# A change to a kernel

A Trainium2 kernel in Tile. Each change is traced through the code before it is run; then its result is given, and at the end why.

## The inputs

From the reference program:

~~~python
D_MODEL = 1024
BATCH = 1
SEQ = 1024
DEPTH = 1
NSA_HEADS = 8
NSA_KV_GROUPS = 2
NSA_HPG = NSA_HEADS // NSA_KV_GROUPS
NSA_HEAD_DIM = 64
N_NSA_BRANCH = 3
CMP_LEN = 32
CMP_STRIDE = 16
CMP_HIDDEN = 128
SLC_LEN = 64
SLC_TOPK = 16
WINDOW = 512
Q_BLOCK = 128
FORCE_SCORE = 1.0e4
GLA_HEADS = 4
GLA_DK = 64
GLA_DV = 128
GLA_GATE_RANK = 16
GLA_GATE_TAU = 16.0
GLA_CHUNK = 64
ROPE_THETA = 500000.0
ROPE_DIM = NSA_HEAD_DIM // 4
D_FF = (8 * D_MODEL + 3 * 256 - 1) // (3 * 256) * 256
EPS = 1e-6
NEG_INF = -1e30
NSA_Q_COLS = NSA_HEADS * NSA_HEAD_DIM
NSA_KV_COLS = N_NSA_BRANCH * 2 * NSA_KV_GROUPS * NSA_HEAD_DIM
NSA_GATE_COLS = NSA_HEADS * N_NSA_BRANCH
GLA_QK_COLS = GLA_HEADS * GLA_DK
GLA_V_COLS = GLA_HEADS * GLA_DV
MERGE_COLS = 2 * D_MODEL
IN_COLS = NSA_Q_COLS + NSA_KV_COLS + NSA_GATE_COLS + 2 * GLA_QK_COLS + 2 * GLA_V_COLS + GLA_GATE_RANK + MERGE_COLS
kernel_name = 'hybrid_nsa_gla_gated_merge_block'
_drawn_inputs = setup_inputs
def setup_inputs(seed: int = 0) -> dict:
    key = jax.random.key(seed)
    ks = jax.random.split(key, 20)
    L = DEPTH
    def nrm(k, shape, scale):
        return jax.random.normal(k, shape, jnp.float32) * scale
    flat_blk = CMP_LEN * NSA_HEAD_DIM
    return {
        'x': nrm(ks[0], (BATCH, SEQ, D_MODEL), 1.0),
        'norm_mix': 1.0 + nrm(ks[1], (L, D_MODEL), 0.02),
        'w_in': nrm(ks[2], (L, D_MODEL, IN_COLS), D_MODEL ** -0.5),
        'cmp_pe_k': nrm(ks[3], (L, CMP_LEN, NSA_HEAD_DIM), 0.1),
        'cmp_pe_v': nrm(ks[4], (L, CMP_LEN, NSA_HEAD_DIM), 0.1),
        'cmp_k_w1': nrm(ks[5], (L, flat_blk, CMP_HIDDEN), flat_blk ** -0.5),
        'cmp_k_w2': nrm(ks[6], (L, CMP_HIDDEN, NSA_HEAD_DIM), CMP_HIDDEN ** -0.5),
        'cmp_v_w1': nrm(ks[7], (L, flat_blk, CMP_HIDDEN), flat_blk ** -0.5),
        'cmp_v_w2': nrm(ks[8], (L, CMP_HIDDEN, NSA_HEAD_DIM), CMP_HIDDEN ** -0.5),
        'gla_gate_w2': nrm(ks[9], (L, GLA_GATE_RANK, GLA_QK_COLS), GLA_GATE_RANK ** -0.5),
        'gla_gate_b': nrm(ks[10], (L, GLA_QK_COLS), 0.1),
        'gla_norm': 1.0 + nrm(ks[11], (L, GLA_DV), 0.02),
        'w_up_nsa': nrm(ks[12], (L, NSA_Q_COLS, D_MODEL), NSA_Q_COLS ** -0.5),
        'w_up_gla': nrm(ks[13], (L, GLA_V_COLS, D_MODEL), GLA_V_COLS ** -0.5),
        'w_out': nrm(ks[14], (L, D_MODEL, D_MODEL), D_MODEL ** -0.5),
        'norm_ffn': 1.0 + nrm(ks[15], (L, D_MODEL), 0.02),
        'w_ffn_gate': nrm(ks[16], (L, D_MODEL, D_FF), D_MODEL ** -0.5),
        'w_ffn_up': nrm(ks[17], (L, D_MODEL, D_FF), D_MODEL ** -0.5),
        'w_ffn_down': nrm(ks[18], (L, D_FF, D_MODEL), D_FF ** -0.5),
        'norm_final': 1.0 + nrm(ks[19], (D_MODEL,), 0.02),
    }
def setup_inputs(seed=0):
    import zlib
    import numpy as np
    out = dict(_drawn_inputs(seed))
    spreads = {}
    factors = {'norm_mix': 3.578,
     'cmp_pe_k': 8.0,
     'cmp_pe_v': 20.92,
     'gla_gate_b': 3.536,
     'gla_norm': 7.603,
     'norm_ffn': 11.771,
     'norm_final': 8.021}
    for name, (base, spread) in spreads.items():
        noise = np.random.default_rng([zlib.crc32(name.encode()), seed]).standard_normal(out[name].shape)
        drawn = base * np.exp(spread * noise) if base else spread * noise
        out[name] = jnp.asarray(drawn.astype(out[name].dtype))
    for name, factor in factors.items():
        out[name] = (out[name] * factor).astype(out[name].dtype)
    return out
~~~

## The kernel

This version passes the check below. Parts that the changes do not touch are left out, as marked.

~~~python
from collections import deque
from contextlib import ExitStack
import numpy as np
import concourse.bass as bass
import concourse.tile as tile
from concourse import mybir
from concourse._compat import with_exitstack
F32 = mybir.dt.float32
F32R = mybir.dt.float32r
BF = mybir.dt.bfloat16
U8 = mybir.dt.uint8
AF = mybir.ActivationFunctionType
OP = mybir.AluOpType
AX = mybir.AxisListType.X
T, D, DFF = 1024, 1024, 2816
NK, NB, NF, NM = D // 128, T // 128, DFF // 128, D // 128
# ... lines 17 to 24 left out
NP, MH = NF // 2, NM // 2
# ... lines 26 to 58 left out
class Fill:
# ... lines 60 to 71 left out
    def cost(self):
        return sum(c for c, _ in self.q)
# ... lines 74 to 79 left out
NBIG, NMID, NSMALL = 16, 10, 8
NU, FINE = 4, 3
class Plan:
    def __init__(self, brs, fill, unit):
        self.fill, self.unit = fill, unit
        self.t, self.free = 0.0, dict(A=0.0, D=0.0, P=0.0)
# ... lines 86 to 93 left out
        for b in brs:
            if (b.g, b.i) != seen:
                seen = (b.g, b.i)
                self.prep.append((*seen, len(self.scores)))
            for fn, n in b.scores():
                self.scores.append((b, fn, n))
            b.ready = None
            ts = b.turns()
            for k, (fn, n) in enumerate(ts):
                self.turns.append((b, fn, n, k == len(ts) - 1))
# ... lines 104 to 108 left out
    def prepare(self):
        u = self.prep.popleft()[:2]
        self.unit(*u)
        t = self.on("D", self.t, 404.0)
        t = self.on("P", t, 2061.0)
        t = self.on("D", t, 808.0)
        self.known[u] = self.on("P", t, 2748.0)
# ... lines 116 to 122 left out
        held = 0 if b.br == 0 else 1
# ... lines 124 to 126 left out
    def score(self):
# ... lines 128 to 138 left out
        t = self.on("D", self.t, 65 + 1.041 * w * m)
        t = self.on("A", max(t, pf), m * (237 + 0.833 * w))
        self.s.append(t + LAT)
        self.s.sort()
        t = self.on("D", t, 150.0)
        t = max(self.on("D", t, 130 + 0.52 * w if b.br else 330.0), self.on("A", t, 187 + 0.833 * w) if b.br and n == 2 else 0.0)
# ... lines 145 to 153 left out
    def turn(self):
        b, fn, n, last = self.turns.popleft()
        later = fn()
# ... lines 157 to 159 left out
        t = self.on("D", t, 68 + 267.0 * n)
        self.tb.append(t + LAT)
        self.tb.sort()
        self.pend.append((t + LAT, later, n, b, last))
        if last and b.br:
            self.p += [self.t + LAT] * (1 if b.nkb <= PAIR else 2)
    def value_at(self):
        if not self.pend:
            return None
        t, _, _, b, _ = self.pend[0]
        return max(t, self.o) if b.br == 0 and b.j == 0 else t
    def value(self):
        _, later, n, b, last = self.pend.popleft()
        later()
        self.t += 218.0 * n if b.br else 436.0
        if last and b.br == 2 and b.j == 1:
            t = self.on("A", self.t, 478.0)
            t = self.on("D", t, 670.0)
            self.o = t + LAT
    def run(self):
        ops = dict(T=(self.turn_at, self.turn), S=(self.score_at, self.score), P=(self.value_at, self.value))
        while self.scores or self.turns or self.pend:
            at = {k: ops[k][0]() for k in ops}
            now = [k for k in ops if at[k] is not None and at[k] <= self.t]
            if now:
                ops[now[0]][1]()
                continue
            nxt = min((v, k) for k, v in at.items() if v is not None)
            if self.fill.q and self.d <= self.t and nxt[0] > self.t + WAIT:
                cost, fn = self.fill.q.popleft()
                self.t += cost
                said = fn()
                if said == "pause":
                    self.d = self.on("A", self.t, 478.0) + LAT
                elif said in ("part", "load"):
                    self.d = self.t + (LOADED if said == "load" else LOADED / 2)
                    self.on("A", self.t + 2500.0, 1040.0)
                continue
            self.t = nxt[0] if not self.fill.q or nxt[0] <= self.t + WAIT else min(nxt[0], self.d)
@with_exitstack
def layer_kernel(ctx, tc, a, outT):
    nc = tc.nc
# ... lines 202 to 211 stand in the diff
            banks["open"].close()
        banks["open"] = ExitStack()
        banks["pool"] = banks["open"].enter_context(
            tc.tile_pool(name=nm, bufs=1, space=bass.MemoryType.PSUM, reuse_waits="tile"))
        banks["tags"] = tags
    def bank(tag, n=512):
        return banks["pool"].tile([128, n], F32, name=tag, bufs=banks["tags"][tag])
    ctx.callback(lambda: banks["open"].close())
    ctx.enter_context(tc.manual_schedule(engines={mybir.EngineType.PE}))
    def ps_s():
        return bank("s", 1024)
    def ps_t():
        return bank("t")
    def ps_o():
        return bank("o")
    def ps_d():
        return bank("d")
    def ps_m():
        return bank("m")
    psum("pp1", m=2, t=4, o=1, d=1)
    def big(nm, dt=F32, shape=(1024,)):
        return sb.tile([128, *shape], dt, name=nm, tag="c", bufs=NBIG)
    def prob(nm, dt=F32, shape=(1024,)):
        return sb.tile([128, *shape], dt, name=nm, tag="p", bufs=4)
    def row(nm, dt=F32, shape=(1024,)):
        return rows.tile([128, *shape], dt, name=nm, tag="h", bufs=2 * NK)
    def mid(nm, dt=F32, shape=(512,)):
        return cur["pool"].tile([128, *shape], dt, name=nm, tag=cur["tag"], bufs=cur["bufs"])
    def small(nm, dt=F32, shape=(256,)):
        return sb.tile([128, *shape], dt, name=nm, tag="e", bufs=NSMALL)
    def tiny(nm, n, bufs=2):
        return sb.tile([128, n], F32, name=nm, bufs=bufs)
    def f(ap):
        return ap.bitcast(F32)
    def hs(hf):
        return slice(512 * hf, 512 * (hf + 1))
# ... lines 248 to 257 left out
    cmb = mcst.tile([128, NB, 64], BF, name="cmb")
    lev = mcst.tile([128, NLV, 64], U8, name="lev")
    gains = cst.tile([128, 3, NK], F32, name="gains")
    ggain = mcst.tile([128, 1], F32, name="ggain")
    eps = cst.tile([128, 1], F32, name="eps")
    w2b = mcst.tile([17, 256], F32, name="w2b")
    def load_consts():
        load(ident, a["consts"][:, CI:CI + 128])
        load(tri, a["consts"][:, CTRI:CTRI + 128])
        load(cmul, a["consts"][:, CMUL:CMUL + 64])
        load(ggain, a["gla_norm"])
        load(w2b, a["gla_w2b"])
        V.tensor_copy(identb, ident)
        t = big("cst1")
        load(t[:, :768], a["consts"][:, CMD:CMD + 768])
        V.tensor_copy(mdb, t[:, 0:128])
        V.tensor_copy(meb, t[:, 128:256])
        V.tensor_copy(cmb.rearrange("p b n -> p (b n)"), t[:, 256:768])
        t = big("cst2")
        load(t[:, :64 * NLV], a["consts"][:, CLEV:CLEV + 64 * NLV])
# ... lines 278 to 292 stand in the diff
        PE.matmul(ps, wh, xh, start=first, stop=False)
        PE.matmul(ps, wh, xl, start=False, stop=False)
        PE.matmul(ps, wl, xh, start=False, stop=last)
    def dense(jobs, two=True, per=1, ready=None):
        w, out = dict(ready or {}), []
        def load(n, o):
            if n < len(jobs) and o < jobs[n][0].shape[1] and (n, o) not in w:
                w[n, o] = half_weights(jobs[n][0], o)
        def at(n):
            def getw(k):
                wh, wl = w[n, k // 4 * 4]
                return wh[:, k % 4, :], wl[:, k % 4, :]
            return getw
        out += [(0.0, lambda: load(0, 0)), (0.0, lambda: load(0, 4))]
        for n in range(len(jobs)):
            items = jobs[n][1](at(n))
            cut = (len(items) // 2 if two else 0) + 4 * per
            out.append((0.0, lambda n=n: load(n + 1, 0)))
            out += items[:cut]
            out.append((0.0, lambda n=n: load(n + 1, 4)))
            out += items[cut:]
        return out
    def products(getw, bank, xh, xl, w0, evac, fine=False):
        st, out, n = {}, [], len(xh)
        def at(k, i):
            if k + i == 0:
                st["p"] = bank()
            wh, wl = getw(w0 + k)
            w, x = ((wh, xh[k]), (wh, xl[k]), (wl, xh[k]))[i]
            PE.matmul(st["p"], w, x, start=k + i == 0, stop=k == n - 1 and i == 2)
            if k == n - 1 and i == 2:
                evac(st["p"])
                return "pause"
        for k in range(n):
            if fine:
                out += [(216.0, lambda k=k, i=i: at(k, i)) for i in range(3)]
            else:
                out.append((648.0, lambda k=k: [at(k, i) for i in range(3)][2]))
        return out
    def rms_sums(parts, st):
        for i, blocks in enumerate(parts):
            for b, blk in enumerate(blocks):
                PE.matmul(st[:, b:b + 1], blk, ones[:, 0:1], start=i + b == 0,
                          stop=i == len(parts) - 1 and b == len(blocks) - 1)
    def rms_root(st, n, denom, r, tmp=None):
        v, q = [t[:, :n] for t in tmp or (tiny("nv", 32), tiny("nq", 32))]
        S.activation(q, st[:, :n], AF.Ln, scale=1.0 / denom, bias=eps)
        V.tensor_scalar(v, st[:, :n], -0.5 / denom, -0.5 * EPS, op0=OP.mult, op1=OP.add)
        S.activation(q, q, AF.Exp, scale=-0.5)
        V.tensor_mul(v, v, q)
        V.tensor_mul(v, v, q)
        V.scalar_tensor_tensor(r, v, 1.5, q, op0=OP.add, op1=OP.mult)
    def diagonals(r):
        n, part, out = r.shape[1], r, []
        for i in range(2):
            q = sb.tile([128, 4], F32R, name="rq", bufs=4)[:, :n]
            V.tensor_copy(q, part)
            dg = mid("dg", F32R, (4, 128))[:, :n, :]
            V.tensor_tensor(dg, ident[:, None, :].to_broadcast([128, n, 128]),
                            f(q)[:, :, None].to_broadcast([128, n, 128]), OP.mult)
            out.append(dg.rearrange("p a b -> p (a b)"))
# ... lines 354 to 363 left out
        S.activation(out, z, AF.Abs)
        S.activation(out, out, AF.Exp, scale=-1.0)
        S.activation(out, out, AF.Ln, bias=1.0)
        V.scalar_tensor_tensor(out, z, 0.0, out, op0=OP.min, op1=OP.subtract)
    V.memset(ones, 1.0)
    V.memset(eps, EPS)
    V.tensor_copy(onesr, ones)
    log_exp()
    warm = prob("warm", BF)[:, :512]
    V.memset(warm, 0.0)
    wp = ps_d()
    for i in range(9):
        PE.matmul(wp, warm[:, 0:128], warm, start=i == 0, stop=i == 8)
    hh, hl, w0 = [], [], []
    rbc = cst.tile([128, 1024], F32, name="rbc")
    rtok = mcst.tile([128, NB], F32, name="rtok")
    ssq = big("ssq")
    def load(dst, src):
        tc.keep_in_program_order(SP.dma_start(dst, src))
# ... lines 383 to 389 stand in the diff
            load(xf[:, hs(0)], a["xT"][:, k, hs(0)])
            if k == 0:
                load(gains, a["gains"])
            load(wf, a["w_s"][:, k, :])
            load(xf[:, hs(1)], a["xT"][:, k, hs(1)])
            for hf in range(2):
                x, hi = xf[:, hs(hf)], th[:, hs(hf)]
                S.activation(hi, x, AF.Copy, scale=gains[:, 0, k:k + 1])
                if hf == 0:
                    S.activation(wh, wf, AF.Copy)
                V.scalar_tensor_tensor(tl[:, hs(hf)], x, gains[:, 0, k:k + 1], f(hi), op0=OP.mult, op1=OP.subtract)
                if hf == 0:
                    (P if k > 1 else V).tensor_tensor(wl, wf, f(wh), OP.subtract)
        w0.append((wh, wl))
        if k == 0:
            S.activation(ssq, xf, AF.Square)
        else:
            S.activation(xf, xf, AF.Square)
            if k < NK - 1:
                P.tensor_add(ssq, ssq, xf)
        hh.append(th)
        hl.append(tl)
# ... lines 412 to 414 left out
    qg = [big(f"qg{i}", shape=(2, 512)) for i in range(2)]
    kg = [big(f"kg{i}", shape=(2, 512)) for i in range(2)]
    def scaled(dst, ps, hf, s=None):
        if s is None:
            V.tensor_mul(dst, ps, rbc[:, hs(hf)])
        else:
            V.scalar_tensor_tensor(dst, ps, s, rbc[:, hs(hf)], op0=OP.mult, op1=OP.mult)
    V.tensor_add(ssq, ssq, xf)
    ssh, ssl = big("ssh", F32R), big("ssl", F32R)
    for hf in range(2):
        S.activation(ssh[:, hs(hf)], ssq[:, hs(hf)], AF.Copy)
        V.tensor_tensor(ssl[:, hs(hf)], ssq[:, hs(hf)], f(ssh[:, hs(hf)]), OP.subtract)
    acc = [ps_m(), ps_m(), ps_t(), ps_t(), ps_t(), ps_t()]
    dst = [x[hf][:, i, :] for x, i in ((qg, 0), (qg, 1), (kg, 0)) for hf in range(2)]
    for k in range(NK):
        wh, wl = w0[k]
        for hf in range(2):
            if k == NK - 1 and hf == 1:
                for h, sp in enumerate((ps_o(), ps_d())):
                    PE.matmul(sp, onesr, ssh[:, hs(h)], start=True, stop=False)
                    PE.matmul(sp, onesr, ssl[:, hs(h)], start=False, stop=True)
                    rms_root(sp, 512, float(D), rbc[:, hs(h)], [mid("nv"), mid("nq")])
            for m in range(3):
                three(acc[2 * m + hf], wh[:, bs(m)], wl[:, bs(m)], hhf[hf][k], hlf[hf][k], k == 0, k == NK - 1)
    for n in range(6):
        hf = n % 2
# ... lines 441 to 445 left out
    def root_turned():
        ps = ps_o()
        for b in range(NB):
            PE.matmul(ps[:, b:b + 1], rbc[0:1, bs(b)], ones[0:1, 0:1], start=True, stop=True)
        V.tensor_copy(rtok, ps[:, :NB])
    def proj(evac, bank=ps_m, fine=False):
# ... lines 452 to 462 left out
    def token_proj(src, ncol, per, evac, after={}):
        parts = []
        for k in range(NK):
            if k % per == 0:
                wh, wl = big("th", F32R), big("tl", F32R)
            o = (k % per) * ncol
            part(src[:, k, :], wh[:, o:o + ncol], wl[:, o:o + ncol], wf=mid("wt") if ncol > NA else None)
            parts.append((wh[:, o:o + ncol], wl[:, o:o + ncol]))
        for b in range(NB):
            ps = ps_t()[:, :ncol]
            for k, (wh, wl) in enumerate(parts):
                PE.matmul(ps, hh[k][:, bs(b)], wh, start=k == 0, stop=False)
                PE.matmul(ps, hh[k][:, bs(b)], wl, start=False, stop=False)
                PE.matmul(ps, hl[k][:, bs(b)], wh, start=False, stop=k == NK - 1)
# ... lines 477 to 479 left out
    vs = [big(f"vs{i}", F32R, (2, 4, 128)) for i in range(4)]
# ... lines 481 to 488 left out
        V.scalar_tensor_tensor(lo, src, rt, f(hi), op0=OP.mult, op1=OP.subtract)
    vgd = dr.tile([NB, 128, 512], F32, name="vgd")
    def evac_b(ps, b, rt):
        t = mid("vt")
        S.activation(t, ps, AF.Copy, scale=rt)
        SP.dma_start(vgd[b], t)
    token_proj(a["w_b"], 512, 2, evac_b)
    lsg = [None] * 4
    lrT = [small("lrT") for _ in range(4)]
    for t in lrT:
        P.memset(t[0:32, :], 1.0)
# ... lines 500 to 504 left out
    def decay(p):
        z = mid("z")
        lsg[p] = mid("lsg", shape=(2, 256))
# ... lines 508 to 512 left out
    st = [[mcst.tile([128, 256], F32, name=f"st{i}{j}") for j in range(2)] for i in range(2)]
    for i in range(2):
        for j in range(2):
            P.memset(st[i][j], 0.0)
    obd = dr.tile([128, GH, T], F32, name="obd")
    ob2 = dr.tile([128, GH, T], F32, name="ob2")
    CH = {}
    XQ = [[prob("xq", shape=(4, 2, 2, 64)) for _ in range(2)] for _ in range(2)]
    for i in range(2):
        for g in range(2):
            P.memset(XQ[i][g], 0.0)
    def gla_prep(c):
# ... lines 525 to 532 left out
        d["v"] = mid("vc")
        SP.dma_start(d["v"], vgd[c])
        xx = d["x"] = [big("xx", shape=(4, 2, 128)), big("xx", shape=(4, 2, 128))]
# ... lines 536 to 538 left out
        for g, n in ((0, 4), (1, NLV - 4)):
            for i in range(4 * g, 4 * g + n):
                h = LEVELS[i]
                v = lv(cum, h)
                P.tensor_tensor(lv(xx[g][:, i - 4 * g], h), v,
# ... lines 544 to 546 left out
            for i in range(4 * g, 4 * g + n):
# ... lines 548 to 553 left out
                P.tensor_tensor(x[:, :, :, :h], x[:, :, :, :h], lv(d["k"], h)[:, :, :, :h], OP.mult)
# ... lines 555 to 564 left out
        d["at"] = mid("at", shape=(2, 2, 128))
# ... lines 566 to 574 left out
            V.tensor_mul(d["at"][:, :, o, :], ps[:, :256].rearrange("p (j t) -> p j t", j=2),
                         ident[:, None, :].to_broadcast([128, 2, 128]))
# ... lines 577 to 587 left out
    def gla_out(c):
        d = CH[c]
        po = ps_d()
        for hd in range(GH):
            j, o = hd // 2, hd % 2
            if c:
                PE.matmul(po[:, bs(hd)], st[c % 2][j][:, bs(o)], d["cum"][:, j, :], start=True, stop=False)
            PE.matmul(po[:, bs(hd)], d["v"][:, bs(hd)], d["at"][:, j, o, :], start=not c, stop=True)
        ot = mid("ot", shape=(GH, 128))
        S.activation(ot.rearrange("p h t -> p (h t)"), po, AF.Copy)
        SP.dma_start(obd[:, :, bs(c)], ot)
# ... lines 599 to 606 left out
    def gla_state(c):
# ... lines 608 to 612 left out
        for j in range(2):
            for o in range(2):
                r = slice(64 * o, 64 * o + 64)
                V.scalar_tensor_tensor(st[(c + 1) % 2][j][r, bs(o)], st[c % 2][j][r, bs(o)], d["ls"][r, j:j + 1],
                                       ps[r, 256 * j + 128 * o:256 * j + 128 * (o + 1)], op0=OP.mult, op1=OP.add)
    after = {2: [lambda: turn_rank(0)], 3: [lambda: decay(0)], 4: [lambda: turn_rank(1)],
             5: [lambda: decay(1), lambda: gla_prep(0)]}
# ... lines 620 to 622 left out
    V.tensor_scalar(gate, gate, 1.0, None, op0=OP.add)
# ... lines 624 to 653 left out
    P.memset(kc, 0.0)
    vc = [[mcst.tile([128, 128], F32R, name=f"vc{g}{o}") for o in range(2)] for g in range(NG)]
    def compress_job(kv):
        d = {}
        def evac(p, hf):
            if hf == 0:
                d["s"] = [big("kst") for _ in range(NG)]
                d["w1"] = [big("w1", shape=(8, 128)) for _ in range(2)]
                for i in range(2):
                    SP.dma_start(d["w1"][i], a["cmp_w1"][kv][:, 8 * i:8 * i + 8, :])
                d["w2"], d["pe"] = small("w2"), tiny("pe", 16)
                SP.dma_start(d["w2"][:, :128], a["cmp_w2"][kv])
                SP.dma_start(d["pe"], a["cmp_pe"][kv])
            for g in range(NG):
                r = slice(64 * g, 64 * g + 64)
                t, bc = d["s"][g], rbc[r, hs(hf)]
                V.tensor_mul(t[0:64, hs(hf)], p[r, :], bc)
                if hf == 0:
                    V.tensor_mul(t[64:128, 0:511], p[r, 1:512], rbc[r, 1:512])
                else:
                    V.tensor_mul(t[64:128, 511:1023], p[r, :], bc)
            if hf == 0:
                b = d["b"] = mid("pb")[:, :128]
# ... lines 677 to 680 left out
        def hidden(g):
            def fn():
                if g == 0:
                    d["ph"] = ps_m()
# ... lines 685 to 697 left out
        def turned():
            ps = ps_m()
# ... lines 700 to 702 left out
            P.memset(hd, 0.0)
            S.activation(hd[:, :128].rearrange("p (g n) -> p g n", g=NG)[:, :, 0:63],
                         ps[:, :128].rearrange("p (g n) -> p g n", g=NG)[:, :, 0:63], AF.Copy)
        def second():
            ps = ps_m()
# ... lines 708 to 728 left out
    def key_job(br):
        def evac(p, hf):
            if hf == 0:
                ks[br] = [big(f"ks{br}{g}", F32R) for g in range(NG)]
            rc, rs = mid("rc"), mid("rs")
            SP.dma_start(rc, a["rope"][:, 0, hs(hf)])
            SP.dma_start(rs, a["rope"][:, 1, hs(hf)])
            kt, sw = mid("krt"), mid("ksw")
# ... lines 737 to 747 left out
    zd = dr.tile([20, 128, T], F32, name="zd")
    def gate_job(j, bank=ps_m, fine=False):
        def evac(p, hf):
            t = mid("zt")
            if j < 4:
                e = mid("ze")
                V.tensor_mul(t, p, rbc[:, hs(hf)])
                log_sigmoid(e, t)
                S.activation(e, e, AF.Exp)
                P.tensor_tensor(t, t, e, OP.mult)
            else:
                S.activation(t, p, AF.Copy)
                P.tensor_tensor(t, t, rbc[:, hs(hf)], OP.mult)
            SP.dma_start(zd[j, :, hs(hf)], t)
        return a["w_t"][12 + j], proj(evac, bank, fine)
    j0, h0, t0, s0 = compress_job(0)
    j1, h1, t1, s1 = compress_job(1)
    w1, w2 = dense([j1]), dense([key_job(0)])
    fill.add(dense([j0]) + w1[:7] + h0 + w1[7:16] + t0 + w1[16:] + s0 + w2[:7] + h1 + w2[7:16] + t1 + w2[16:] + s1
# ... lines 767 to 771 left out
    qr = [[big(f"qr{g}{h}", shape=(2, 512)) for h in range(2)] for g in range(NG)]
# ... lines 773 to 775 left out
    def squares(h, hf):
        tz, sq = prob("tz", shape=(2, 512)), mid("sq")
        SP.dma_start(tz[:, 0, :], obd[:, h, hs(hf)])
        SP.dma_start(tz[:, 1, :], zd[h, :, hs(hf)])
        qh, ql = mid("qh", F32R), mid("ql", F32R)
        S.activation(sq, tz[:, 0, :], AF.Square)
        S.activation(qh, sq, AF.Copy)
        P.tensor_tensor(ql, sq, f(qh), OP.subtract)
# ... lines 784 to 786 left out
    for n, (h, hf) in enumerate(pieces):
        if n + 1 < len(pieces):
            ahead.append(squares(*pieces[n + 1]))
# ... lines 790 to 794 left out
        nv, nq = mid("nv"), mid("nq")
        rms_root(ps, 512, float(GDV), nq, [nv, nq])
        t = tz[:, 0, :]
        V.scalar_tensor_tensor(t, t, ggain, nq, op0=OP.mult, op1=OP.mult)
        V.tensor_mul(t, t, tz[:, 1, :])
        SP.dma_start(ob2[:, h, hs(hf)], t)
# ... lines 801 to 809 left out
    def unit(g, i):
# ... lines 811 to 813 left out
        SP.dma_start(rp, a["rope"][:, :, bs(i)])
# ... lines 815 to 817 left out
        P.tensor_mul(qa, qt, rp[:, 0:1, :].to_broadcast([128, 2, 128]))
        P.tensor_mul(qb, qb, rp[:, 1:2, :].to_broadcast([128, 2, 128]))
        P.tensor_add(qa, qa, qb)
        both = big("qs", F32R, (2, 2, 2, 128))
        qs = d["qs"] = [both[:, 0], both[:, 1]]
        for par in range(2):
# ... lines 824 to 826 left out
            P.tensor_tensor(qs[par][r, 1], qa[r], f(qs[par][r, 0]), OP.subtract)
            P.tensor_tensor(qs[par][o, 1], qa[r], f(qs[par][r, 0]), OP.subtract)
        d["gt"] = gate[:, i, 12 * g:12 * g + 12].rearrange("p (h b) -> p b h", b=3)
    class Branch:
# ... lines 831 to 914 left out
        def turned(self, pt, c):
            th, tl = mid("pth", F32R), mid("ptl", F32R)
# ... lines 917 to 919 left out
        def cmp_turn(self):
# ... lines 921 to 924 left out
            def later():
                d["o"] = ps_o()
                po = d["o"].rearrange("p (j h q) -> p j h q", j=2, h=2)
                for t in parts:
                    for par in range(2):
                        PE.matmul(po[:, :, par, :], vc[self.g][par], t[:, 0:256].rearrange("p (j q) -> p j q", j=2),
                                  start=t is parts[0] and par == 0, stop=False)
            return later
        def turn(self, kb, n):
# ... lines 934 to 938 left out
            def later():
                last = self.br == 2 and kb + n == self.nkb and self.j == 1
                po = d["o"][:, 256 * self.j:256 * (self.j + 1)]
                for t in parts:
                    for b in range(n):
                        k = self.k0 + kb + b
                        PE.matmul(po, vs[k // 2][:, k % 2, 2 * (self.br - 1) + self.g, :], t[:, 256 * b:256 * (b + 1)],
                                  start=False, stop=last and t is parts[1] and b == n - 1)
                if last:
                    self.finish()
            return later
        def finish(self):
# ... lines 951 to 953 left out
            if oa[g][hf] is None:
                oa[g][hf] = big("oa", shape=(2, 512))
            fo = mid("fo")
# ... lines 957 to 964 left out
    ud = dr.tile([NM, 128, T], F32, name="ud")
    obh, obl = [], []
    def up_job(m):
        def make(getw):
            def evac(p, hf):
                t = mid("zt")
                S.activation(t, p, AF.Copy)
                SP.dma_start(ud[m, :, hs(hf)], t)
# ... lines 973 to 979 left out
    def load_ob(n):
        hf = n // 2
        for h in (2 * (n % 2), 2 * (n % 2) + 1):
            if hf == 0:
                obh.append(row("obh", F32R))
                obl.append(row("obl", F32R))
            th, tl, t = obh[h][:, hs(hf)], obl[h][:, hs(hf)], row("obf", shape=(512,))
            SP.dma_start(t, ob2[:, h, hs(hf)])
            S.activation(th, t, AF.Copy)
            (V if h % 2 else P).tensor_tensor(tl, t, f(th), OP.subtract)
        if n < 3:
            return "part"
        ups = dense([up_job(m) for m in range(NM - NU, NM)], per=FINE)
        n = len(ups) - 8 * FINE
        fill.add(ups[:n] + [(0.0, lambda: early.update({(0, o): half_weights(a["w_up"][0], o) for o in (0, 4)}))] + ups[n:])
# ... lines 995 to 999 left out
    for g in range(NG):
        for j in range(2):
            th, tl = big("oah", F32R), big("oal", F32R)
# ... lines 1003 to 1005 left out
            oah.append(th)
            oal.append(tl)
    fill.flush()
    psum("pp3", m=7, o=1)
    mg = [[None] * NK for _ in range(2)]
    def merge_job(m):
        def make(getw):
            out, ps = [], {}
            for hf in range(2):
                def keep_ps(p, hf=hf):
                    ps[hf] = p
                def evac(p, hf=hf):
                    za, zb = mid("za"), mid("zb")
                    SP.dma_start(za, zd[4 + m, :, hs(hf)])
                    SP.dma_start(zb, zd[12 + m, :, hs(hf)])
                    if m >= NM - NU:
                        u = mid("u")
                        SP.dma_start(u, ud[m, :, hs(hf)])
                    S.activation(za, za, AF.Sigmoid)
                    S.activation(zb, zb, AF.Sigmoid)
                    if m >= NM - NU:
                        P.tensor_tensor(zb, u, zb, OP.mult)
                    else:
                        V.tensor_mul(zb, ps[hf], zb)
                    V.tensor_mul(za, za, p)
                    V.tensor_add(za, za, zb)
                    t = mg[hf][m] = row("mg", F32R, (2, 512))
                    S.activation(t[:, 0, :], za, AF.Copy)
                    V.tensor_tensor(t[:, 1, :], za, f(t[:, 0, :]), OP.subtract)
                if m < NM - NU:
                    out += products(getw, ps_m, [t[:, hs(hf)] for t in obh], [t[:, hs(hf)] for t in obl], 4, keep_ps)
                out += products(getw, ps_m, [t[:, hs(hf)] for t in oah], [t[:, hs(hf)] for t in oal], 0, evac)
            return out
        return a["w_up"][m][:, 0:4 if m >= NM - NU else 8, :], make
    fill.add(dense([merge_job(m) for m in range(NM)], ready=early))
    fill.flush()
# ... lines 1042 to 1054 stand in the diff
                S.activation(sq, xv, AF.Square)
                if m == 0:
                    sacc[hf] = sq
                else:
                    V.tensor_add(sacc[hf], sacc[hf], sq)
            return products(getw, ps_m, [t[:, 0, :] for t in mg[hf]],
                            [t[:, 1, :] for t in mg[hf]], 0, evac)
        return a["w_out"][m], make
# ... lines 1063 to 1082 stand in the diff
    fill.add(dense([out_job(0, m) for m in range(NM)], False))
    fill.flush()
    work = dense([out_job(1, m) for m in range(NM)], False)
    fill.add(work[:11] + [(900.0, lambda: total(ps_o(), [sacc[0]], rbc[:, hs(0)])), (0.0, first_blocks)] + work[11:])
# ... lines 1087 to 1114 stand in the diff
            self.w, self.ps, self.s = {}, {}, {}
        def load(self):
# ... lines 1117 to 1123 stand in the diff
            if nm not in r:
                x, y = dict(S1=("21", "22"), S2=("S1", "11"), S3=("11", "21"), S4=("12", "S2"))[nm]
                x, y = self.sums(x), self.sums(y)
                t = r[nm] = fa.tile([128, 512], F32, name="ws", tag="ws", bufs=4)
                V.tensor_tensor(t, x, y, OP.add if nm == "S1" else OP.subtract)
# ... lines 1129 to 1136 stand in the diff
            wh, wl = self.w.pop(nm)
            if first:
                self.ps[bank] = ps_m()
            for k in range(MH):
                xh, xl = XB[x, k][:, 0, :], XB[x, k][:, 1, :]
                ps, c = self.ps[bank], slice(128 * k, 128 * k + 128)
                PE.matmul(ps, wh[:, c], xh, start=first and k == 0, stop=False, skip_group_check=not first)
                PE.matmul(ps, wh[:, c], xl, start=False, stop=False, skip_group_check=not first)
                PE.matmul(ps, wl[:, c], xh, start=False, stop=k == MH - 1, skip_group_check=not first)
        def copy(self, nm, bank):
            t = self.s[nm] = mid("sc")
            S.activation(t, self.ps[bank], AF.Copy)
        def after(self, what):
            s, ps = self.s, self.ps
            if what.startswith("="):
                self.done(self.p, what[1:], None, ps.pop(what[1:]))
            elif what.startswith("copy"):
                self.copy(what[4], what[5])
            if what == "11":
                V.tensor_add(s["1"], ps.pop("B"), s["1"])
                self.done(self.p, "11", s.pop("1"), None)
            elif what == "copy3A":
                P.tensor_tensor(s["3"], s["3"], s.pop("5"), OP.add)
# ... lines 1160 to 1165 left out
    SEVEN = (("11", "11", "A", True, "copy1A"), ("12", "21", "B", True, "11"), ("S2", "T2", "A", False, "copy2A"),
             ("S1", "T1", "C", True, "copy5C"), ("S3", "T3", "A", False, "copy3A"), ("S4", "22", "C", False, "12"),
             ("22", "T4", "A", False, "21"))
# ... lines 1169 to 1171 left out
    actd = [[dr.tile([128, 512], F32, name="actd") for _ in range(7)] for _ in range(NP)]
    G, U = {}, {}
    def gated(p, blk, t, ps):
        if t is None:
            t = mid("g")
        S.activation(t, t if ps is None else ps, AF.Silu)
        G[p, blk] = t
    def raised(p, blk, t, ps):
        g = G.pop((p, blk))
        if t is None:
            t = g
        V.tensor_mul(t, g, t if ps is None else ps)
        U[blk] = t
        d = actd[p]
        if blk == "11":
            SP.dma_start(d[0], t)
        elif blk == "22":
            SP.dma_start(d[5], t)
        elif blk == "12":
            t1, t2 = mid("t1"), mid("t2")
            V.tensor_sub(t1, t, U.pop("11"))
            SP.dma_start(d[3], t1)
            V.tensor_sub(t2, U["22"], t1)
            SP.dma_start(d[2], t2)
            P.tensor_tensor(t, U.pop("22"), t, OP.subtract)
            SP.dma_start(d[4], t)
            U["T2"] = t2
        else:
            SP.dma_start(d[1], t)
            t4 = mid("t4")
            P.tensor_tensor(t4, t, U.pop("T2"), OP.subtract)
            SP.dma_start(d[6], t4)
    pairs = []
    for p in range(NP):
        pairs += [Pair(a["w_gate"], p, gated), Pair(a["w_upf"], p, raised)]
    todo = [(pairs[0], s) for s in EIGHT[:4]] + [(pairs[1], s) for s in SEVEN[:2]] + [(pairs[0], s) for s in EIGHT[4:]]
    todo += [(pairs[1], s) for s in SEVEN[2:]] + [(q, s) for q in pairs[2:] for s in SEVEN]
    loads = deque(pairs)
    for _ in range(2):
        loads.popleft().load()
    def prepare(i):
        if i < len(todo):
            q, s = todo[i]
            if s is SEVEN[0] and loads:
                loads.popleft().load()
            q.prep(s)
    prepare(0)
    prepare(1)
    for i, (q, s) in enumerate(todo):
        prepare(i + 2)
        q.product(*s)
        if i < len(todo) - 1:
            q.after(s[4])
        if i == 0:
# ... lines 1226 to 1236 stand in the diff
    sums = [[], []]
    def plus(blk, mp, ps):
# ... lines 1239 to 1245 stand in the diff
        else:
            sums[n].append(sq)
    def store(blk, mp, hf, eng):
        m = mp + (MH if blk[0] == "2" else 0)
        xv = x1[blk, mp]
        if eng is V:
            V.scalar_tensor_tensor(xv, xv, gains[:, 2, m:m + 1], rbc[:, hs(hf)], op0=OP.mult, op1=OP.mult)
        else:
            S.activation(xv, xv, AF.Copy, scale=gains[:, 2, m:m + 1])
            P.tensor_tensor(xv, xv, rbc[:, hs(hf)], OP.mult)
        SP.dma_start(outT[:, m, hs(hf)], xv)
    def load_wd(nm, p):
        if (nm, p) not in wd:
            t = wd[nm, p] = fb.tile([128, 512], F32, name="wd", tag="wd" + nm, bufs=NP)
            SP.dma_start(t, a["w_down"][p][int(nm[1]) - 1][int(nm[0]) - 1])
# ... lines 1261 to 1274 stand in the diff
            if n == 2:
                V.tensor_sub(s2, t, s2)
                return s2
        else:
# ... lines 1279 to 1296 stand in the diff
        q.after(s[4])
        psum("pp4", m=8)
        log_exp()
        for i, (n, p) in enumerate(todo):
            if p == 0:
                if n in (0, 1, 3):
                    ps[BANK[n]] = [ps_m() for _ in range(MH)]
                if n in (0, 1, 2, 6):
                    load_x1(("11", "12", "22", 0, 0, 0, "21")[n])
            if i + 3 < len(todo):
# ... lines 1307 to 1316 stand in the diff
                PE.matmul(dst, wh[:, c], xh, start=first and p == 0, stop=False, skip_group_check=not first)
                PE.matmul(dst, wh[:, c], xl, start=False, stop=False, skip_group_check=not first)
                PE.matmul(dst, wl[:, c], xh, start=False, stop=p == NP - 1, skip_group_check=not first)
                if p == NP - 1:
# ... lines 1321 to 1332 stand in the diff
    cuts = np.cumsum([0, 512, 768, 24, 256, 256, 512, 16, 512, 2048])
    q, kv, gn, qg, kg, vg, lr, r, gm = [w[:, cuts[i]:cuts[i + 1]] for i in range(9)]
    kvb = [kv[:, 128 * i:128 * (i + 1)] for i in range(6)]
    def ktile(m, c=128):
        k, n = m.shape
        return np.ascontiguousarray(m.reshape(k // 128, 128, n // c, c).transpose(2, 1, 0, 3))
    def cols(v):
        return np.ascontiguousarray(v.reshape(NK, 128).T)
    o = {}
    o["xT"] = np.ascontiguousarray(g["x"][0].T.reshape(NK, 128, T).transpose(1, 0, 2))
    o["gains"] = np.ascontiguousarray(np.stack(
        [cols(g["norm_mix"][0]), cols(g["norm_ffn"][0]), cols(g["norm_final"])], 1))
    o["gla_norm"] = np.ascontiguousarray(g["gla_norm"][0][:, None])
    o["w_t"] = ktile(np.concatenate([qg, kg, kvb[0], kvb[1], kvb[2], kvb[4], q, r, gm], 1))
    o["w_s"] = ktile(np.concatenate([qg, kg[:, :128]], 1), 384)[0]
    o["w_a"] = ktile(np.concatenate([kvb[3], kvb[5], gn, lr], 1), NA)[0]
    o["w_b"] = ktile(vg, 512)[0]
    o["gla_w2b"] = np.concatenate([g["gla_gate_w2"][0], g["gla_gate_b"][0][None, :]], 0)
    o["cmp_w1"] = np.stack([g[k][0].reshape(16, 128, 128).transpose(1, 0, 2) for k in ("cmp_k_w1", "cmp_v_w1")])
    o["cmp_w2"] = np.stack([np.concatenate([g[k][0]] * 2, 1) for k in ("cmp_k_w2", "cmp_v_w2")])
# ... lines 1353 to 1357 left out
    o["w_down"] = np.ascontiguousarray(g["w_ffn_down"][0].reshape(NP, 2, 128, 2, 512).transpose(0, 1, 3, 2, 4))
# ... lines 1359 to 1361 left out
def kernel(**inputs):
# ... lines 1363 to 1373 left out
    return np.ascontiguousarray(y.transpose(2, 1, 0).reshape(1, T, D))
~~~

## The check

Each version is built for the chip and then run in the instruction-level simulator with its race detector on. The run must end, and the outputs must be finite and agree with the reference within bounds. A version can fail by a data race, a semaphore race, a deadlock, NaN or inf, wrong values, a read of memory that it has not written, or a refusal by the build. The simulator fills memory that was never written with NaN and refuses most reads of bytes that still belong to an earlier tile. Tile gives a tile its slot at its first write; tiles of one tag take their slots in the order in which the code first writes them, while other ready work may be reordered; a deadlock over slots is found when the kernel is built.

## Change 1, to the kernel above

~~~diff
--- before.py
+++ after.py
@@ -202,10 +202,11 @@
     V, S, P, PE, SP = nc.vector, nc.scalar, nc.gpsimd, nc.tensor, nc.sync
     cst = ctx.enter_context(tc.tile_pool(name="cst", bufs=1))
     dr = ctx.enter_context(tc.tile_pool(name="dr", bufs=1, space=bass.MemoryType.DRAM))
+    wpool = tc.alloc_tile_pool(name="wp", bufs=1)
     mcst = tc.alloc_tile_pool(name="mcst", bufs=1)
     sb = tc.alloc_tile_pool(name="sb", bufs=1)
     rows = tc.alloc_tile_pool(name="rows", bufs=1, side="right")
-    cur = dict(pool=sb, tag="b", bufs=NMID, raw=("wf", 2))
+    cur = dict(pool=sb, tag="b", bufs=NMID)
     banks = {}
     def psum(nm, **tags):
         if "open" in banks:
@@ -278,15 +279,14 @@
         V.tensor_copy(lev.rearrange("p b n -> p (b n)"), t[:, :64 * NLV])
     def part(src, wh, wl, eng=None, wf=None):
         n = src.shape[1]
-        tag, bufs = cur["raw"]
-        wf = (cur["pool"].tile([128, 512], F32, name="wf", tag=tag, bufs=bufs) if wf is None else wf)[:, :n]
+        wf = (wpool.tile([128, 512], F32, name="wf", bufs=2) if wf is None else wf)[:, :n]
         SP.dma_start(wf, src)
         S.activation(wh, wf, AF.Copy)
         (eng or V).tensor_tensor(wl, wf, f(wh), OP.subtract)
     def half_weights(src, o):
         n = min(4, src.shape[1] - o)
-        wh = cur["pool"].tile([128, 4, 128], F32R, name="wh", bufs=3)
-        wl = cur["pool"].tile([128, 4, 128], F32R, name="wl", bufs=3)
+        wh = wpool.tile([128, 4, 128], F32R, name="wh", bufs=3)
+        wl = wpool.tile([128, 4, 128], F32R, name="wl", bufs=3)
         part(*[t.rearrange("p a b -> p (a b)") for t in (src[:, o:o + n, :], wh[:, :n, :], wl[:, :n, :])], eng=P)
         return wh, wl
     def three(ps, wh, wl, xh, xl, first, last):
@@ -383,7 +383,7 @@
     for k in range(NK):
         if k % 2 == 0:
             wh2, wl2 = big("w0h", F32R, (2, 512)), big("w0l", F32R, (2, 512))
-        xf, wf = big("xf"), sb.tile([128, 512], F32, name="wf", bufs=2)[:, :384]
+        xf, wf = big("xf"), wpool.tile([128, 512], F32, name="wf", bufs=2)[:, :384]
         th, tl = row("hh", F32R), row("hl", F32R)
         wh, wl = wh2[:, k % 2, :384], wl2[:, k % 2, :384]
         with tc.high_priority():
@@ -1042,13 +1042,14 @@
     sb.release()
     mcst.release()
     fa = tc.alloc_tile_pool(name="fa", bufs=1, reuse_waits="tile")
-    cur.update(pool=fa, tag="t", bufs=20, raw=("wr", 10))
+    cur.update(pool=fa, tag="t", bufs=15)
     x1d = [[dr.tile([128, 512], F32, name="x1d") for _ in range(NM)] for _ in range(2)]
     sacc = [None, None]
     def out_job(hf, m):
         def make(getw):
             def evac(p):
-                xv, sq = mid("xr"), mid("sq")
+                xv = fa.tile([128, 512], F32, name="xr", bufs=3)
+                sq = mid("sacc") if m == 0 else fa.tile([128, 512], F32, name="sq", bufs=2)
                 SP.dma_start(xv, a["xT"][:, m, hs(hf)])
                 V.tensor_add(xv, p, xv)
                 SP.dma_start(x1d[hf][m], xv)
@@ -1063,20 +1064,21 @@
     def split(src, th, tl, eng):
         S.activation(th, src, AF.Copy)
         eng.tensor_tensor(tl, src, f(th), OP.subtract)
-    def total(st, sq, r):
+    def total(st, sq, r, tmp=None):
         for i, t in enumerate(sq):
             PE.matmul(st, ones, t, start=i == 0, stop=i == len(sq) - 1)
-        rms_root(st, 512, float(D), r, [mid("nv"), mid("nq")])
-    XB, raw1 = {}, []
+        rms_root(st, 512, float(D), r, tmp or [mid("nv"), mid("nq")])
+    XB = {}
+    xnd = [[dr.tile([128, 512], F32, name="xnd") for _ in range(NM)] for _ in range(2)]
     def normed(hf, m):
         t = mid("xn")
         SP.dma_start(t, x1d[hf][m])
         V.scalar_tensor_tensor(t, t, gains[:, 1, m:m + 1], rbc[:, hs(hf)], op0=OP.mult, op1=OP.mult)
+        SP.dma_start(xnd[hf][m], t)
         return t
     def first_blocks():
         for m in range(NM):
             t = normed(0, m)
-            raw1.append(t)
             b = XB["11" if m < MH else "21", m % MH] = fa.tile([128, 2, 512], F32R, name="xb", tag="xb", bufs=8)
             split(t, b[:, 0, :], b[:, 1, :], V)
     log_exp()
@@ -1087,28 +1089,31 @@
     fill.flush()
     rows.release()
     fr = tc.alloc_tile_pool(name="fr", bufs=1, side="right", reuse_waits="tile")
-    later = []
     def block(nm, j, t, eng, tag=None):
         b = XB[nm, j] = fr.tile([128, 2, 512], F32R, name="xt", tag="x" + (tag or nm), bufs=MH)
         split(t, b[:, 0, :], b[:, 1, :], eng)
     def second_blocks():
-        for j in range(MH):
-            b12 = normed(1, j)
-            block("12", j, b12, V, "T4")
-            later.append([j, b12])
-        for j in range(MH):
-            b22 = normed(1, MH + j)
-            block("22", j, b22, P if j % 2 else V)
-            later[j].append(b22)
-    def sums_of_blocks(j, b12, b22):
-        t1, t2 = mid("t1"), mid("t2")
-        V.tensor_sub(t1, b12, raw1[j])
-        V.tensor_sub(t2, b22, t1)
-        block("T2", j, t2, V)
-        block("T1", j, t1, P)
-        V.tensor_sub(b22, b22, b12)
-        block("T3", j, b22, P)
-        V.tensor_sub(raw1[MH + j], raw1[MH + j], t2)
+        for m in range(NM):
+            if m < MH:
+                block("12", m, normed(1, m), V, "T4")
+            else:
+                block("22", m - MH, normed(1, m), P if m % 2 else V)
+    def again(hf, m):
+        t = mid("xa")
+        SP.dma_start(t, xnd[hf][m])
+        return t
+    def sums_of_blocks(j):
+        b11, b12, b22 = again(0, j), again(1, j), again(1, MH + j)
+        V.tensor_sub(b11, b12, b11)
+        V.tensor_sub(b12, b22, b12)
+        V.tensor_sub(b22, b22, b11)
+        block("T2", j, b22, V)
+        block("T1", j, b11, P)
+        block("T3", j, b12, P)
+        b21 = again(0, MH + j)
+        V.tensor_sub(b21, b21, b22)
+        last.append(b21)
+    last = []
     class Pair:
         def __init__(self, src, p, done):
             self.src, self.p, self.done = src, p, done
@@ -1117,7 +1122,7 @@
             self.raw = {}
             for i in range(2):
                 for o in range(2):
-                    t = self.raw[f"{i + 1}{o + 1}"] = fa.tile([128, 512], F32, name="wr", tag="wr", bufs=10)
+                    t = self.raw[f"{i + 1}{o + 1}"] = fa.tile([128, 512], F32, name="wr", tag="wr", bufs=8)
                     SP.dma_start(t, self.src[2 * self.p + i][:, 4 * o:4 * o + 4, :].rearrange("p a b -> p (a b)"))
         def sums(self, nm):
             r = self.raw
@@ -1129,8 +1134,8 @@
             return r[nm]
         def prep(self, step):
             t = self.sums(step[0])
-            wh = fa.tile([128, 512], F32R, name="wh", bufs=3)
-            wl = fa.tile([128, 512], F32R, name="wl", bufs=3)
+            wh = wpool.tile([128, 512], F32R, name="wh", bufs=3)
+            wl = wpool.tile([128, 512], F32R, name="wl", bufs=3)
             split(t, wh, wl, P)
             self.w = dict(self.w, **{step[0]: (wh, wl)})
         def product(self, nm, x, bank, first, after):
@@ -1226,11 +1231,11 @@
             total(ps_o(), [sacc[1]], rbc[:, hs(1)])
             second_blocks()
         if i == 3:
-            for x in later:
-                sums_of_blocks(*x)
+            for j in range(MH):
+                sums_of_blocks(j)
         if i == 9:
             for j in range(MH):
-                block("T4", j, raw1[MH + j], P)
+                block("T4", j, last[j], P)
     fr.release()
     fb = tc.alloc_tile_pool(name="fb", bufs=1, side="right", reuse_waits="tile")
     x1, wd = {}, {}
@@ -1239,7 +1244,7 @@
         xv = x1[blk, mp]
         V.tensor_add(xv, xv, ps)
     def square(blk, mp, n):
-        sq = fa.tile([128, 512], F32, name="sq", tag="wr", bufs=10) if sums[n] else mid("sq")
+        sq = fa.tile([128, 512], F32, name="sq", tag="wr", bufs=8) if sums[n] else mid("sq")
         S.activation(sq, x1[blk, mp], AF.Square)
         if sums[n]:
             V.tensor_add(sums[n][0], sums[n][0], sq)
@@ -1261,14 +1266,23 @@
         return wd[nm, p]
     def load_x1(blk):
         for mp in range(MH):
-            t = x1[blk, mp] = mid("x1")
+            if blk != "21":
+                t = mid("x1")
+            else:
+                tag = ("xr", 3) if mp < 3 else ("sq", 2)
+                t = fa.tile([128, 512], F32, name="x1", tag=tag[0], bufs=tag[1])
+            x1[blk, mp] = t
             m, hf = mp + (MH if blk[0] == "2" else 0), int(blk[1]) - 1
             SP.dma_start(t, x1d[hf][m])
     def weight(n, p):
+        if n == 0 and p < 3:
+            t = fa.tile([128, 512], F32, name="wr", tag="wr", bufs=8)
+            SP.dma_start(t, a["w_down"][p][0][0])
+            return t
         w = {nm: load_wd(nm, p) for nm in (("11",), ("12",), ("21", "22"), ("21", "22"), ("22",), ("12",), ("22",))[n]}
         if n in (0, 1, 6):
             return w[("11", "12", 0, 0, 0, 0, "22")[n]]
-        s2 = wd["11", p]
+        s2 = load_wd("11", p)
         t = fa.tile([128, 512], F32, name="ws", tag="ws", bufs=4)
         if n in (2, 3):
             V.tensor_add(t, w["21"], w["22"])
@@ -1279,18 +1293,21 @@
             V.tensor_sub(t, w["22" if n == 4 else "12"], s2)
         return t
     def operands(n, p):
-        ar = fa.tile([128, 512], F32, name="ar", tag="wr", bufs=10)
+        ar = fa.tile([128, 512], F32, name="ar", tag="wr", bufs=8)
         SP.dma_start(ar, actd[p][n])
         x = fa.tile([128, 2, 512], F32R, name="xb", tag="xb", bufs=8)
-        wh = fa.tile([128, 512], F32R, name="wh", bufs=3)
-        wl = fa.tile([128, 512], F32R, name="wl", bufs=3)
+        wh = wpool.tile([128, 512], F32R, name="wh", bufs=3)
+        wl = wpool.tile([128, 512], F32R, name="wl", bufs=3)
         split(weight(n, p), wh, wl, P)
         split(ar, x[:, 0, :], x[:, 1, :], V)
         return wh, wl, x[:, 0, :], x[:, 1, :]
+    def roots(n):
+        total(ps_m(), sums[n], rbc[:, hs(n)], [fa.tile([128, 512], F32, name="nv", tag="ws", bufs=4) for _ in range(2)])
     BANK = "ABABABA"
     OUT = ("11", "11", "12", "22", "22", "12", "21")
     todo = [(n, p) for n in range(7) for p in range(NP)]
     ready, ps = deque(), {}
+    late = [(blk, mp) for mp in range(MH) for blk in ("22", "12")]
     with tc.manual_schedule(engines={mybir.EngineType.SP}):
         for i in range(3):
             ready.append(operands(*todo[i]))
@@ -1307,10 +1324,11 @@
                 ready.append(operands(*todo[i + 3]))
             wh, wl, xh, xl = ready.popleft()
             if n == 6 and p == 3:
-                total(ps_m(), sums[1], rbc[:, hs(1)])
-                for mp in range(MH):
-                    store("22", mp, 1, P)
-                    store("12", mp, 1, V)
+                roots(1)
+            if n == 6 and p >= 5:
+                for blk, mp in late[:2 if p < 7 else 1]:
+                    store(blk, mp, 1, P if blk == "22" and mp < 3 else V)
+                late = late[2 if p < 7 else 1:]
             first = n in (0, 1, 3)
             for mp in range(MH):
                 dst, c = ps[BANK[n]][mp], bs(mp)
@@ -1321,12 +1339,13 @@
                     plus(OUT[n], mp, dst)
                     if n in (1, 4, 5, 6):
                         square(OUT[n], mp, int(OUT[n][1]) - 1)
-        total(ps_m(), sums[0], rbc[:, hs(0)])
+        roots(0)
         for mp in range(MH):
             store("11", mp, 0, P)
             store("21", mp, 0, V)
     fa.release()
     fb.release()
+    wpool.release()
 def layout(inp):
     g = {k: np.asarray(v) for k, v in inp.items()}
     w = g["w_in"][0]
~~~

### Trace

1. Hunks in order.
- 202: new pool `wpool`, left side, below `mcst`; `cur` loses `raw`.
- 278 and 383: `wf` (2), `wh` (3), `wl` (3) move to `wpool`.
- 1042: tag `t` goes 20→15; `xr` (3) and `sq` (2) get tags of their own; `m == 0` squares become `mid("sacc")`.
- 1063: `total` takes `tmp`; new DRAM tiles `xnd`; `raw1` goes.
- 1087: `later` goes; `again`, `last` and a new `sums_of_blocks`.
- 1117, 1129: `wr` 10→8, `wh`/`wl` in `wpool`.
- 1226: calls at `i == 3` and `i == 9`.
- 1239–1279: `square` in the smaller `wr`; `x1` of "21" in `xr`/`sq`; weights (0, p<3) in `wr`; `load_wd("11", p)`; `roots`; `late`.
- 1307, 1321: stores spread over steps; `wpool.release()`.

2. Space. `wpool`: wf 2×2 KiB, wh 3×2, wl 3×2 = 16 KiB. In the first phase the same 16 KiB leave `sb`. Second phase before: t 40, wr 20, wh+wl 12, xb 32, ws 8 = 112 KiB. After: t 30, wr 16, xr 6, sq 4, xb 32, ws 8 = 96, plus `wpool` 16 = 112 KiB. `fr`, `fb` and `rows` keep their sizes. The totals are equal. Left-side stack order is wpool, mcst, sb; then sb, mcst released, fa placed, fa released, `wpool.release()` last. That nests.

3. Does `tag="xr"` meet the slots of `name="xr"`? `bank` passes only `name=tag` with counts that differ by name, so an unnamed tag follows the name. They are one tag, and the total of step 2 holds.

4. Are 16 `xnd` tiles in a pool of `bufs=1` a deadlock? `x1d` is built by the same comprehension, and all of its tiles are live until `load_x1` at the end; under a single shared slot that version could not finish. So separate DRAM storage is given, and `xnd` is the same construction.

5. Who writes `xnd` before `again`? `normed` writes `xnd[hf][m]` after the scaling and before the split, which only reads `t`. `first_blocks` covers hf 0, m 0..7; `second_blocks` at `i == 0` covers hf 1, m 0..7. `again` runs at `i == 3`. The Trainium skill's page on DMA warns that two DMAs on one queue are unordered without a completion semaphore; the tracked DRAM tile gives the read its wait, as `x1d` written and then read in `normed` already needs.

6. Arithmetic of `sums_of_blocks`. Old: t1 = b12−b11, t2 = b22−t1, T3 = b22−b12, T4 = b21−t2. New: b11 ← b12−b11 (t1); b12 ← b22−b12 (T3, b22 still original); b22 ← b22−b11 (t2); b21 ← b21−b22 (t2). T2 takes b22, T1 takes b11, T3 takes b12, `last[j]` becomes T4. Same values; the in-place forms are elementwise with equal patterns.

7. Can tag `t` run dry at 15? Out phase: sacc0, sacc1, nv, nq and passing `xn` tiles. At `i == 3`: gated tiles so far (the `EIGHT` table is left out; at most the four blocks of a pair), `last` up to 3, plus b11, b12, b22, b21: at most 11. From 4 to 9: `last` 4, G and U together 4, a copy or two: about 10. Steady SEVEN: three G, one or two U, up to four `sc`, then t1, t2: below 15. Lines 1160-1165 are left out, so this is a bound from the printed table. Down phase: x1 "11", "12", "22" = 12, plus the first `sq` of each half = 14. "21" is in `xr` (mp 0,1,2) and `sq` (mp 3), idle by then. `roots` uses `ws`. 14 fits in 15.

8. Can `wr` at 8 lock? Pairs 0 and 1 take all 8. `prepare(4)`, called at i=2, traces pairs[2]'s four loads, which need pair 0's tiles released; pair 0's last preparation is index 9. Does that preparation wait on something behind those loads? It needs wh/wl slots freed by products up to index 6, with operands from `first_blocks`, `second_blocks` and pair 1, all loaded or traced earlier. SP is not yet under `manual_schedule`, so a load without a slot need not hold other DMAs; and even held in order, the `again` reads behind it serve T1, T2 and T3, first used by SEVEN's third step, index 10. No cycle. With 10 slots two of those loads waited the same way. pairs[3] loads at index 15's preparation, and pair 1's last is index 14.

9. Down phase, `wr`, SP in order. The three first `operands` take ar and wr weight: 6 slots. At i=0 the fourth ar makes 7; its weight (0,3) goes to `load_wd`. Later at most four ar and a short-lived square: within 8. Those first DMAs read `actd[0..2][0]`, stored long before; the last stores, `d[1]` and `d[6]`, follow in `q.after`. `fb` waits on readers of `fr`, all products already traced. No wait points forward.

10. `wd["11", p]`, p<3. First step reads `w_down[p][0][0]`, which equals `load_wd`'s index for "11". At n=2 `s2 = load_wd("11", p)` loads it for p 0..2, and for p≥3 returns the cached tile, unmodified until then. `V.tensor_sub(s2, t, s2)` then stores the difference that n=4 and 5 read. Tag `wd11` gets 11 tiles in 11 slots.

11. wh/wl at 3: `operands(i+3)` is traced before step i's matmuls, so a fourth tile waits on step i. Step i's operands were written earlier, and PE does not wait for the new tile; S and P can proceed with other work. Closed.

12. `roots(1)` at n=6, p=3: squares of "22" (n=4) and "12" (n=5) are complete. PSUM: A holds 4 banks, B's 4 are evacuated by `plus`, so `ps_m()` has a bank. nv, nq in `ws`: n=6 uses no `ws`, so two slots come free after n=5's splits. `rbc[:, hs(1)]` has no remaining older reader.

13. `late`: eight entries; p=5 and 6 take 2 each, p=7 to 10 one each: 2+2+1+1+1+1 = 8. All end in column 2, so hf 1 is right. In SP order a store sits ahead of later ar loads; its producers on S, P or V need only x1 and `rbc`, so no cycle. GpSimd operands are SBUF only. `roots(0)` follows the squares of "21".

14. Forecast: no fault survives the trace. The riskiest access is `again` on `xnd`, closed by the tracked write in `normed`; next comes the `t` tag at 14 of 15. The residual risk is the table lines that are left out. A pass is expected.

Verdict before the run: it passes the check (chance of passing: 85 in 100).

### Result

The version passed the check.

## Why change 1 passed

A near version deadlocked:

~~~text
DeadlockException: Deadlock detected!
Tile wh_15617 (needed by I-15619, InstActivation from kernel.py::1065) is waiting for a slot of tag 'wh' (without tag= or offset=, a tile's tag is its name) of pool 'wp' (bufs=3); all of that tag's slots are held by wh_15554, wh_15575, wh_15596.
Tile x1_15547 (needed by I-15548, InstDMACopy from kernel.py::1271) is waiting for a slot of tag 't' of pool 'fa' (bufs=15); all of that tag's slots are held by sq_14423, x1_13880, x1_13882, x1_13884, x1_13886, x1_14149, x1_14151, x1_14153, x1_14155, x1_14446, x1_14448, x1_14450, x1_14452, x1_15543, x1_15545.
[cut]
~~~

From that version to this one:

~~~diff
--- before.py
+++ after.py
@@ -1065,8 +1065,8 @@
         S.activation(th, src, AF.Copy)
         eng.tensor_tensor(tl, src, f(th), OP.subtract)
-    def total(st, sq, r):
+    def total(st, sq, r, tmp=None):
         for i, t in enumerate(sq):
             PE.matmul(st, ones, t, start=i == 0, stop=i == len(sq) - 1)
-        rms_root(st, 512, float(D), r, [mid("nv"), mid("nq")])
+        rms_root(st, 512, float(D), r, tmp or [mid("nv"), mid("nq")])
     XB = {}
     xnd = [[dr.tile([128, 512], F32, name="xnd") for _ in range(NM)] for _ in range(2)]
@@ -1267,5 +1267,10 @@
     def load_x1(blk):
         for mp in range(MH):
-            t = x1[blk, mp] = mid("x1")
+            if blk != "21":
+                t = mid("x1")
+            else:
+                tag = ("xr", 3) if mp < 3 else ("sq", 2)
+                t = fa.tile([128, 512], F32, name="x1", tag=tag[0], bufs=tag[1])
+            x1[blk, mp] = t
             m, hf = mp + (MH if blk[0] == "2" else 0), int(blk[1]) - 1
             SP.dma_start(t, x1d[hf][m])
@@ -1297,4 +1302,6 @@
         split(ar, x[:, 0, :], x[:, 1, :], V)
         return wh, wl, x[:, 0, :], x[:, 1, :]
+    def roots(n):
+        total(ps_m(), sums[n], rbc[:, hs(n)], [fa.tile([128, 512], F32, name="nv", tag="ws", bufs=4) for _ in range(2)])
     BANK = "ABABABA"
     OUT = ("11", "11", "12", "22", "22", "12", "21")
@@ -1318,5 +1325,5 @@
             wh, wl, xh, xl = ready.popleft()
             if n == 6 and p == 3:
-                total(ps_m(), sums[1], rbc[:, hs(1)])
+                roots(1)
             if n == 6 and p >= 5:
                 for blk, mp in late[:2 if p < 7 else 1]:
@@ -1333,5 +1340,5 @@
                     if n in (1, 4, 5, 6):
                         square(OUT[n], mp, int(OUT[n][1]) - 1)
-        total(ps_m(), sums[0], rbc[:, hs(0)])
+        roots(0)
         for mp in range(MH):
             store("11", mp, 0, P)
~~~

The place that decides is tag `t` of pool `fa`, cut to `bufs=15`. In the down projection, `load_x1` puts "11", "12" and "22" there: 12 tiles that live until their stores. The first `sq` of each half makes 14. The last four, "21", go to the slots of `xr` (3) and `sq` (2): `tag = ("xr", 3) if mp < 3 else ("sq", 2)`.

The near version used `mid("x1")` for them, so 18 tiles wanted 15 slots. Its message lists twelve older `x1`, `sq_14423` and two new ones, `x1_15543` and `x1_15545`; `x1_15547` waits. The other half's `sq` is absent, likely freed once the `total` matmuls of n=6, p=3 had read it.

SP is under `manual_schedule`, so the blocked load likely holds back the `ar` load of p=3 traced behind it. Then p=3's product cannot run, none of the three `wh` tiles is freed, and `wh_15617` waits. The stores that would free `x1` slots come later in SP order.

`roots` also takes its two temporaries from `ws`, which n=6 no longer uses. By count they alone would just fit in `t` (14 − 1 + 2 = 15), not run. The slot rule comes from the message, the SP order from the code.

On a chip. No chip run of this version is shown, and a pass in the simulator leaves that open.

The trace in hindsight. Step 7 decided it: 12 `x1` plus two `sq` is 14 of 15, with "21" in `xr` and `sq`. Step 14 ranked `again` as riskier than the `t` tag; the near version failed at the tag. Step 11's "Step i's operands were written earlier" holds only while SP's loads are not blocked, so it leans on step 7. The bound in step 7 for the gate and up phase, and step 8's first use of T1 to T3, rested on left-out lines (`EIGHT`); step 4 inferred separate DRAM storage from `x1d`. The pass settles these for the build and simulator only. The message confirms step 3: without `tag=` or `offset=`, a tile's tag is its name.

To carry over. When a shared tag loses slots, count the tiles that live to the end of each phase, and check whether a load waiting for a slot sits ahead of other loads on an engine kept in program order.
